# A change to a kernel

A Trainium2 kernel in raw Bass. Each change is traced through the code before it is run; then its result is given, and at the end why.

## The inputs

From the reference program:

~~~python
D_MODEL = 1024
BATCH = 1
SEQ = 1024
DEPTH = 2
GRID_W = 64
CTX_LEN = 256
CHUNK = 64
LN_EPS = 1e-5
GLA_WIDTH = D_MODEL // 2
GLA_HEADS = 4
GLA_DV = GLA_WIDTH // GLA_HEADS
GLA_DK = GLA_DV // 2
GLA_GATE_RANK = 16
GLA_GATE_NORM = 16.0
GLA_SIZES = (GLA_HEADS * GLA_DK, GLA_HEADS * GLA_DK, GLA_WIDTH, GLA_WIDTH, GLA_GATE_RANK, GLA_GATE_RANK)
GLA_COLS = sum(GLA_SIZES)
RWKV_WIDTH = D_MODEL // 2
RWKV_HEAD_DIM = 64
RWKV_HEADS = RWKV_WIDTH // RWKV_HEAD_DIM
RWKV_DECAY_RANK = 64
RWKV_ICLR_RANK = 64
RWKV_DECAY_SCALE = 0.6065306597
RWKV_GN_EPS = 64e-5
RWKV_SIZES = (RWKV_WIDTH, RWKV_WIDTH, RWKV_WIDTH, RWKV_WIDTH, RWKV_DECAY_RANK, RWKV_DECAY_RANK, RWKV_ICLR_RANK, RWKV_ICLR_RANK)
RWKV_COLS = sum(RWKV_SIZES)
EVEN_IN = GLA_COLS + RWKV_COLS
EVEN_OUT = GLA_WIDTH + RWKV_WIDTH
MLSTM_INNER = 2 * D_MODEL
MLSTM_HEADS = 4
MLSTM_DH = MLSTM_INNER // MLSTM_HEADS
QKV_BLOCK = 4
CONV_K = 3
kernel_name = 'hybrid_gla_rwkv7_mlstm_prefix_flow_block'
~~~

The reference program's inputs, by name, type and shape:

~~~text
x: float32 [1, 1024, 1024]
c: float32 [1, 1024]
ctx: float32 [1, 256, 1024]
c_ctx: float32 [1024]
mod_w: float32 [2, 1024, 3072]
mod_b: float32 [2, 3072]
ln_g: float32 [2, 1024]
ln_b: float32 [2, 1024]
e_w_in: float32 [1, 1024, 3872]
e_w_out: float32 [1, 1024, 1024]
gla_wa2_f: float32 [1, 16, 256]
gla_ba_f: float32 [1, 256]
gla_wa2_b: float32 [1, 16, 256]
gla_ba_b: float32 [1, 256]
gla_norm_g: float32 [1, 128]
rwkv_mu: float32 [1, 2304]
rwkv_w0_f: float32 [1, 512]
rwkv_ww2_f: float32 [1, 64, 512]
rwkv_w0_b: float32 [1, 512]
rwkv_ww2_b: float32 [1, 64, 512]
rwkv_a0_f: float32 [1, 512]
rwkv_wa2_f: float32 [1, 64, 512]
rwkv_a0_b: float32 [1, 512]
rwkv_wa2_b: float32 [1, 64, 512]
rwkv_k_k: float32 [1, 512]
rwkv_k_a: float32 [1, 512]
rwkv_r_k: float32 [1, 512]
rwkv_gn_g: float32 [1, 512]
rwkv_gn_b: float32 [1, 512]
o_w_in: float32 [1, 1024, 4096]
o_w_out: float32 [1, 2048, 1024]
ml_conv_w: float32 [1, 3, 3, 1, 2048]
ml_conv_b: float32 [1, 2048]
ml_wq: float32 [1, 512, 4, 4]
ml_wk: float32 [1, 512, 4, 4]
ml_wv: float32 [1, 512, 4, 4]
ml_wi_f: float32 [1, 6144, 4]
ml_bi_f: float32 [1, 4]
ml_wf_f: float32 [1, 6144, 4]
ml_bf_f: float32 [1, 4]
ml_wi_b: float32 [1, 6144, 4]
ml_bi_b: float32 [1, 4]
ml_wf_b: float32 [1, 6144, 4]
ml_bf_b: float32 [1, 4]
ml_norm_g: float32 [1, 2048]
ml_skip: float32 [1, 2048]
~~~

## The kernel

This version passes the check below. Parts that the changes do not touch are left out, as marked.

~~~python
from itertools import count as count_from
from contextlib import ExitStack, contextmanager
import numpy as np
import concourse.bass as bass
from concourse import mybir
F32 = mybir.dt.float32
F32R = mybir.dt.float32r
I32 = mybir.dt.int32
ALU = mybir.AluOpType
ACT = mybir.ActivationFunctionType
P = 128
D = 1024
# ... lines 13 to 23 left out
EPS_GN = 64e-5
# ... lines 25 to 85 left out
        self.eng, self.sem, self.n = eng, sem, 0
# ... lines 87 to 106 left out
V_GBA = V_MULR + 2
# ... lines 108 to 111 left out
GCOLS = 3 * D // GROUPS4
# ... lines 113 to 125 left out
def mod_columns(dve, G, bank, layer):
    src = G.PS[:, bank:bank + 2, :].rearrange("p a b -> p (a b)")[:, 0:GCOLS].rearrange("p (i g r) -> p g i r", g=GROUPS4, r=32)
# ... lines 128 to 138 left out
def front_phase(nc, A, G, xnat, hi, lo, w, wlr, win):
    with ExitStack() as ctx:
        def sb(n, s):
            return ctx.enter_context(nc.sbuf_tensor(n, s, F32))
# ... lines 143 to 145 left out
def front_program(nc, A, G, xnat, hi, lo, w, wlr, win, modw, modb, modrow, gates_sb, full, rows, c_rows, cols1):
# ... lines 147 to 153 left out
    sems = ("consts x_in c_in c_ps rows_in zeroed modb_in w0 w1 w2 w3 mod_k cols cols_sb cond_sb mod_ps mod_row vec_ps vec_sb gates_ps gate_row "
            "gate_ps gate_sb stored w_in small_in turned taken hi_ok lo_dve lo_pool")
    with phase(nc, sems) as (block, s):
# ... lines 157 to 163 left out
        def _(sp):
            def load(i):
                if i >= 4:
                    sp.wait_ge(s["mod_k"], i - 3)
                if i < KT:
                    sp.dma_start(ring[i % 4], A.mod_w[0, i * P:(i + 1) * P, 0:2 * D]).then_inc(ring_in[i % 4], 16)
                else:
                    k = 2 * (i - KT)
                    sp.dma_start(ring[i % 4].rearrange("p (k n) -> p k n", k=2),
                                 A.mod_w[0, k * P:(k + 2) * P, 2 * D:].rearrange("(k p) n -> p k n", p=P)).then_inc(ring_in[i % 4], 16)
            sp.dma_start(G.cst[:], A.consts[:, 0:G.ends[0]]).then_inc(s["consts"], 16)
            for i in range(KT):
                load(i)
            sp.dma_start(xnat[:, 0:CTXCH, :], A.ctx[0].rearrange("(c p) d -> p c d", p=P)).then_inc(s["x_in"], 16)
            sp.dma_start(xnat[:, CTXCH:NCH, :], A.x[0].rearrange("(c p) d -> p c d", p=P)).then_inc(s["x_in"], 16)
# ... lines 179 to 195 left out
        def _(pe):
# ... lines 197 to 214 left out
            pe.wait_ge(s["consts"], 16)
# ... lines 216 to 223 left out
            pe.wait_ge(s["x_in"], 32)
# ... lines 225 to 418 left out
def values_phase(nc, A, G, hi, lo, free, win, w, wh, wl, wvh, wvl, wlr):
# ... lines 420 to 424 left out
    sems = ("w_in0 w_in1 first_hi first_lo hi_ok lo_pool lr_ps lg_ok m_in0 m_in1 mod_k zeroed modb_in mod_row vec_ps vec_sb gate_ps gate_sb "
            "v_ps v_sb v_out0 v_out1 small step")
    with phase(nc, sems) as (block, s):
# ... lines 428 to 544 left out
def project_phase(nc, A, G, xnat, hi, lo, LW, LA):
    win = A.p["e_w_in"][0].rearrange("(k p) n -> p k n", p=P)
    with ExitStack() as ctx:
        def sb(n, s, t=F32):
            return ctx.enter_context(nc.sbuf_tensor(n, s, t))
# ... lines 550 to 556 left out
        with nc.sbuf_tensor("w_v_hi", [P, KT, 4 * P], F32R) as wvh, nc.sbuf_tensor("w_v_lo", [P, KT, 4 * P], F32R) as wvl:
# ... lines 558 to 586 left out
        sems = ("w_in0 w_in1 hi_ok lo_ok prod evicted mixed posted stored0 stored1 step consts lr_in k_in r_in v_in "
                "pp_ps by_act by_dve sq_ok c_ok ln_ok root e_ok pl_ok ready0 ready1 rk_ok kh_ok st0 st1 st_pl st_bonus pstep half_ok blk_st")
        with phase(nc, sems) as (block, s):
# ... lines 590 to 609 left out
            def _(sp):
# ... lines 611 to 613 left out
                def blocks_away(p, d):
                    sp.wait_ge(s["by_dve"], BY_DVE.index((f"blk{d}", p, 1)) + 1)
                    for i in range(2):
                        for k in range(4):
                            sp.dma_start(A.blk_d[2 * p + i, d, 10 * k:10 * k + 10].rearrange("b s t -> s b t"),
                                         blk[32 * k:32 * k + 32, 5 * i:5 * i + 5].rearrange("s c h t -> s (c h) t")).then_inc(s["blk_st"], 16)
# ... lines 620 to 625 left out
                def prep_io(n):
# ... lines 627 to 629 left out
                    if k == 1 and p:
                        blocks_away(p - 1, 1)
                    if k == 0:
                        if p == 0:
                            load_wab(0)
                        if p:
                            sp.wait_ge(s["kh_ok"], p)
                            sp.dma_start(K, A.v0_d[p - 1]).then_inc(s["v_in"], 16)
                            for i, (at, x) in enumerate(((S_AT, sg[1]), (S_BT, kk), (S_KT, kt[1]), (S_RT, rt[1]))):
# ... lines 639 to 644 stand in the diff
                            in_memory(sp, 2 + 4 * p)
                            sp.dma_start(K, A.k0_d[p]).then_inc(s["k_in"], 16)
                            in_memory(sp, 3 + 4 * p)
                            if p:
                                sp.wait_ge(s["rk_ok"], p)
                            sp.dma_start(R, A.r0_d[p]).then_inc(s["r_in"], 16)
# ... lines 651 to 658 left out
                sp.dma_start(G.cst_pair[:], A.consts[:, G.ends[2]:G.ends[3]]).then_inc(s["consts"], 16)
                for n in range(last + 1):
# ... lines 661 to 663 left out
                            sp.wait_ge(s["lo_ok"], n)
                        load_w(sp, n + 2, w_in[n % 2])
                    prep_io(n)
                    if n - 1 in STORED0:
                        made(sp, n - 1)
# ... lines 669 to 675 stand in the diff
                    sp.wait_ge(st[d], 4 * 64)
                sp.wait_ge(s["st_pl"], 64)
                sp.wait_ge(s["st_bonus"], 64)
                sp.wait_ge(s["blk_st"], 16 * 16 * 4)
            @block.tensor
            def _(pe):
# ... lines 682 to 713 left out
                for n in range(last + 1):
# ... lines 715 to 719 left out
                    for i in range(3):
# ... lines 721 to 723 left out
                        for name, p in PREP_PE.get((n, i), []):
                            if name == "w0":
                                pe.wait_ge(s["lr_in"], 64 * (p + 1))
                                if p == 0:
                                    pe.wait_ge(s["posted"], count(POSTED0, 0))
                                    pe.wait_ge(s["mixed"], 2)
                                    pe.wait_ge(s["consts"], 16)
# ... lines 731 to 743 left out
            def _(act):
# ... lines 745 to 754 left out
                def sigmoids(p, d):
                    if p:
                        act.wait_ge(st[d], 64 * p)
                    for name, dst, j in ((f"w{d}", sg[d], J_W0 + d), (f"a{d}", aa[d], J_A0 + d)):
                        for i in range(3):
# ... lines 760 to 762 left out
                            act.activation(dst[:, t], PS[:, bank, 0:m], ACT.Sigmoid, bias=col(p, j)).then_inc(s["by_act"], 1)
# ... lines 764 to 787 left out
                for n in range(last + 1):
# ... lines 789 to 793 left out
                    src = flat(PS, 3 * (n % 2))
                    if n in MIXED0:
# ... lines 796 to 798 left out
                        act.activation(raw[:, m % 2], src, ACT.Copy).then_inc(s["evicted"], 1)
                    else:
                        slot_free(act, n)
                        if kind == "gg":
                            act.activation(out(n), src, ACT.Silu).then_inc(s["evicted"], 1)
                        else:
                            act.activation(out(n), src, ACT.Copy, scale=0.125 if kind == "gq" else 1.0).then_inc(s["evicted"], 1)
# ... lines 806 to 921 left out
HC = NCH // 2
# ... lines 923 to 926 left out
def block32(k):
    return slice(32 * k, 32 * k + 32)
def rwkv_units(nc, A, G):
    with ExitStack() as ctx:
        def sb(n, s):
            return ctx.enter_context(nc.sbuf_tensor(n, s, F32))
# ... lines 933 to 936 left out
        G.cst_rwkv = sb("cst_rwkv", [P, G.ends[4] - G.ends[3]])
        U, Ut, tmp = sb("blocks", [P, 32, 32]), sb("blocks_t", [P, 32, 32]), sb("block_tmp", [P, 256])
        XQ, XE = sb("inv_first", [P, NCH, 64]), sb("inv_other", [P, NCH, 32])
        Y32, Y64 = sb("y32", [P, NCH, 32]), sb("y64", [P, NCH, 64])
        WU = [sb(f"wu{i}", [P, 4, P]) for i in range(2)]
        QT, GT, HS = sb("QT", [P, NCH, 2, P]), sb("GT", [P, NCH, 2, 64]), sb("HS", [P, NCH, 2, 64])
        Y, yc, sq = sb("Y_rwkv", [P, T]), sb("y_centered", [P, T]), sb("y_square", [P, T])
        S = sb("S_rwkv", [P, 2, NCH, 64])
        bonus, sG = sb("bonus_in", [P, T]), sb("sG_in", [P, T])
        PL, cols = sb("PL_all", [P, 4, 2, NCH]), sb("pair_cols_all", [P, 4, NPAIR])
# ... lines 947 to 953 stand in the diff
            return m // HC, m % NCH
        def half_chunks(n):
            return range(HC * n, HC * n + HC)
        def slots(n):
            return slice(HC * (n % 2), HC * (n % 2) + HC)
        def part(c, at, d=0, n=P):
            return C[:, c, at + P * d:at + P * d + n]
        def diag(d, n, k, j):
            return N[block32(k), 0, d, slots(n), :, block32(j)]
        def pieces(i):
            off, w = PIECES[i]
            return slice(off, off + w), w
        def out_bank(m):
# ... lines 967 to 972 stand in the diff
                    n, c = chunk(m)
# ... lines 974 to 984 stand in the diff
                def blocks_out(n):
                    def away(src, dst, sem):
                        for d in range(2):
                            sp.dma_start(dst[n, d].rearrange("b s t -> b (s t)"),
                                         src[64 * d:64 * d + 40].rearrange("b s t -> b (s t)")).then_inc(sem, 16)
                    sp.wait_ge(s["inv_ok"], n + 1)
                    away(U, A.inv_d, s["zu_st"])
                    sp.wait_ge(s["zt_ok"], n + 1)
# ... lines 993 to 1016 stand in the diff
                def store(p):
                    sp.wait_ge(s["fin"], 3 * (p + 1))
                    sp.dma_start(A.yT_d[p + 4], yc[:]).then_inc(s["st"], 16)
                def gla_in():
                    sp.dma_start(G.lg[:], A.lg_d).then_inc(s["gla_in"], 16)
                    for d in range(2):
                        sp.dma_start(G.wa2[16 * d:16 * d + 16, :, 64 * d:64 * d + 64],
# ... lines 1024 to 1032 stand in the diff
                for m in half_chunks(1):
                    load(m)
                extras(0)
                blocks_out(0)
                blocks_in(1)
                blocks_back(0)
                sp.wait_ge(s["wa_zero"], 1)
                gla_in()
                for n in range(HALVES):
                    if n + 2 < HALVES:
                        for m in half_chunks(n + 2):
                            sp.wait_ge(s["out_dve"], m - NCH + 1)
                            load(m)
# ... lines 1046 to 1048 left out
                    if n + 1 < HALVES:
                        blocks_out(n + 1)
                        if n + 2 < HALVES:
                            blocks_in(n + 2)
# ... lines 1053 to 1057 left out
            def _(pe):
# ... lines 1059 to 1067 left out
                def bx(m):
                    n, c = chunk(m)
                    pe.wait_ge(ld[c], 32 * (m // NCH + 1))
                    if m % HC == 0 and n >= 2:
                        pe.wait_ge(s["wu_sb"], HC * (n - 1))
                    elif m:
                        pe.wait_ge(s["bx_sb"], m)
                    scores(m, S_BT, 0).then_inc(s["bx_ps"], 1)
                def kx(m):
                    n, c = chunk(m)
                    if m % HC == 0 and n >= 2:
                        pe.wait_ge(s["out_dve"], HC * (n - 1))
                        pe.wait_ge(s["out_act"], HC * (n - 1))
                    elif m:
                        pe.wait_ge(s["kx_sb"], m)
                    scores(m, S_KT, 2).then_inc(s["kx_ps"], 1)
                def nat(m):
                    n, c = chunk(m)
                    if m:
                        pe.wait_ge(s["nat_sb"], m)
# ... lines 1088 to 1091 left out
                    last.then_inc(s["nat_ps"], 1)
                def z(m):
                    n, c = chunk(m)
                    pe.wait_ge(s["kx_sb"], m + 1)
                    pe.wait_ge(s["nat_sb"], m + 1)
                    if m:
                        pe.wait_ge(s["z_sb"], m)
                    for d in range(2):
                        for h in range(2):
                            last = pe.matmul(PS[:, 6, (2 * d + h) * 64:(2 * d + h + 1) * 64], AR[m % 2][:, h, d, 0],
# ... lines 1102 to 1110 stand in the diff
                        pe.wait_ge(s["wu_sb"], HC * n)
                    for j in range(HC):
                        for h in range(2):
                            i = 2 * j + h
                            c = slots(n).start + j
                            for b in range(2):
                                for d in range(2):
                                    k1, k2 = PAIRED[d][b]
                                    first = XQ[block32(k1), i, 32 * (k1 % 2):32 * (k1 % 2) + 32] if b == d else XE[block32(k1), i]
                                    last = pe.matmul(PS[block32(k2), 0, 32 * i:32 * i + 32], N[block32(k1), 0, d, c, h, block32(k2)],
                                                     first, start=True, stop=True)
                    last.then_inc(s["y32_ps"], 1)
                def d32(n):
                    pe.wait_ge(s["y32_sb"], n + 1)
                    for j in range(HC):
                        for h in range(2):
                            i = 2 * j + h
                            c = slots(n).start + j
                            for d in range(2):
                                k1, k2 = PAIRED[d][d]
                                last = pe.matmul(PS[block32(k2), 1, 32 * i:32 * i + 32], N[block32(k2), 0, d, c, h, block32(k2)],
                                                 Y32[block32(k2), i], start=True, stop=True)
                    last.then_inc(s["d32_ps"], 1)
                def t32(n):
                    if n + 1 == HALVES:
                        pe.wait_ge(s["out_dve"], HC * n)
                        pe.wait_ge(s["out_act"], HC * n)
                    for j in range(HC):
                        for h in range(2):
                            i = 2 * j + h
                            c = slots(n).start + j
                            for b in range(2):
                                for d in range(2):
                                    k1, k2 = PAIRED[d][b]
                                    last = pe.matmul(PS[block32(k1), 2, 32 * i:32 * i + 32], Y32[block32(k2), i],
                                                     N[block32(k2), 0, d, c, h, block32(k2)], start=True, stop=True)
                    last.then_inc(s["t32_ps"], 1)
                def y64(n):
                    pe.wait_ge(s["d32_sb"], n + 1)
                    for j in range(HC):
                        for h in range(2):
                            i = 2 * j + h
                            c = slots(n).start + j
                            for d in range(2):
                                r1, r2 = HALVED[d]
                                last = pe.matmul(PS[r2, 3 + i // 8, 64 * (i % 8):64 * (i % 8) + 64], N[r1, 0, d, c, h, r2],
                                                 XQ[r1, i], start=True, stop=True)
                    last.then_inc(s["y64_ps"], 1)
                def t64(n):
                    pe.wait_ge(s["y64_sb"], n + 1)
                    pe.wait_ge(s["t32_sb"], n + 1)
                    if n + 1 < HALVES:
                        pe.wait_ge(s["z_sb"], HC * (n + 2))
                    for j in range(HC):
# ... lines 1165 to 1172 left out
                def wu(m):
                    n, c = chunk(m)
                    if m % HC == 0:
                        pe.wait_ge(s["t64_dve"], n + 1)
                        pe.wait_ge(s["t64_act"], n + 1)
                    elif m % HC >= 2:
# ... lines 1179 to 1186 left out
                def out(m):
                    n, c = chunk(m)
                    pe.wait_ge(s["wu_sb"], m + 1)
                    pe.wait_ge(s["rk_sb"], m + 1)
# ... lines 1191 to 1307 left out
            def _(act):
                def nat(m):
                    n, c = chunk(m)
                    act.wait_ge(s["nat_ps"], m + 1)
                    act.activation(C[:, c, S_BT:S_RT], PS[:, 4, :], ACT.Copy)
                    act.activation(C[:, c, S_AT:S_BT], PS[:, 5, 0:2 * P], ACT.Copy)
                    act.activation(part(c, S_V), PS[:, 5, 2 * P:3 * P], ACT.Copy).then_inc(s["nat_sb"], 1)
                def y32(n):
                    act.wait_ge(s["y32_ps"], n + 1)
                    act.activation(Y32[:].rearrange("p i n -> p (i n)"), PS[:, 0, 0:32 * NCH], ACT.Copy).then_inc(s["y32_sb"], 1)
                def t32(n):
                    act.wait_ge(s["t32_ps"], n + 1)
                    for d in range(2):
                        for k1, k2 in PAIRED[d]:
                            last = act.activation(diag(d, n, k1, k2), PS[block32(k1), 2, 0:32 * NCH].rearrange("p (c h n) -> p c h n", h=2, n=32),
# ... lines 1323 to 1329 left out
                def wu(m):
# ... lines 1331 to 1333 left out
                    act.activation(WU[m % 2][:].rearrange("p u n -> p (u n)"), PS[:, m % HC % 2, :], ACT.Copy).then_inc(s["wu_sb"], 1)
# ... lines 1335 to 1346 left out
                def root(p, i):
                    t, w = pieces(i)
                    act.wait_ge(s["vr_ps"], 3 * p + i + 1)
                    act.activation(sq[:, t], PS[:, 7, 0:w], ACT.Ln, scale=1.0 / 64, bias=eps[:]).then_inc(s["vr_sb"], 1)
                    if i == 2:
                        act.wait_ge(s["vr_sb"], 3 * (p + 1))
# ... lines 1353 to 1358 stand in the diff
                def use_stage(n):
                    p = (n - 2) // 2 if n % 2 == 0 and n else None
                    t32(n)
                    t64(n)
                    wu(HC * n)
                    for j, m in enumerate(half_chunks(n)):
                        if j + 1 < HC:
                            wu(m + 1)
                        out(m)
                        if p is not None and 1 <= j <= 3:
                            square(p, j - 1)
                        if p is not None and j >= 3:
# ... lines 1371 to 1378 stand in the diff
                    else:
                        y32(n)
                    use_stage(n)
                for i in range(3):
                    square(3, i)
                for i in range(3):
                    root(3, i)
# ... lines 1386 to 1397 stand in the diff
                        pool.wait_ge(s["zt_st"], 32 * n)
                    step.link(pool.memset(U[:].rearrange("b s t -> b (s t)")[0:104, 0:32 * 32:33], 1.0))
                    for k in range(30, 0, -1):
                        w = 31 - k
                        prod = tmp[0:104, 0:k * w].rearrange("b (i j) -> b i j", i=k)
                        step.link(pool.tensor_tensor(prod, U[0:104, 0:k, k:k + 1].broadcast_to([104, k, w]),
                                                     U[0:104, k:k + 1, k + 1:32].broadcast_to([104, k, w]), ALU.mult))
                        ins = pool.tensor_tensor(U[0:104, 0:k, k + 1:32], U[0:104, 0:k, k + 1:32], prod, ALU.add)
                        if k > 1:
                            step.link(ins)
                        else:
                            step.publish(ins, s["inv_ok"], n + 1)
                    pool.tensor_copy(Ut[0:104], U[0:104].rearrange("b s t -> b t s")).then_inc(s["zt_ok"], 1)
            @block.vector
            def _(dve):
                step = Steps(dve, s["step"])
                def bx(m):
                    n, c = chunk(m)
                    dve.wait_ge(s["bx_ps"], m + 1)
# ... lines 1417 to 1420 left out
                    last.then_inc(s["bx_sb"], 1)
                def kx(m):
                    dve.wait_ge(s["kx_ps"], m + 1)
                    if m >= 2:
                        dve.wait_ge(s["z_ps"], m - 1)
                    for h in range(2):
                        last = dve.tensor_tensor(AR[m % 2][:, h].rearrange("p a b c -> p (a b c)"), PS[:, 2 + h, :], G.c("score"), ALU.mult)
                    last.then_inc(s["kx_sb"], 1)
                def rk(m):
                    n, c = chunk(m)
                    dve.wait_ge(s["kx_sb"], m + 1)
                    dve.tensor_tensor(RK_[:, c], AR[m % 2][:, :, 0, 1], AR[m % 2][:, :, 1, 1], ALU.add).then_inc(s["rk_sb"], 1)
                def z(m):
                    n, c = chunk(m)
                    dve.wait_ge(s["z_ps"], m + 1)
                    dve.tensor_copy(C[:, c, S_Z:S_AT], PS[:, 6, 0:2 * P]).then_inc(s["z_sb"], 1)
                def d32(n):
                    dve.wait_ge(s["d32_ps"], n + 1)
                    for d in range(2):
                        k1, k2 = PAIRED[d][d]
                        last = dve.tensor_copy(XQ[block32(k2), :, 32 * (k1 % 2):32 * (k1 % 2) + 32],
                                               PS[block32(k2), 1, 0:32 * NCH].rearrange("p (i n) -> p i n", n=32))
                    last.then_inc(s["d32_sb"], 1)
                def y64(n):
                    dve.wait_ge(s["y64_ps"], n + 1)
# ... lines 1446 to 1461 left out
                def chain(p, i):
                    dve.wait_ge(s["ch_ps"], CHAIN * p + i + 1)
                    for d in range(2):
                        c, c1 = ORDER[d][i], ORDER[d][i + 1]
                        last = dve.scalar_tensor_tensor(S[:, d, c1], PS[:, 7, 64 * d:64 * d + 64], PL[:, p, d, c:c + 1], HS[:, c, d],
# ... lines 1467 to 1489 left out
                def score_stage(n):
                    p = (n - 3) // 2 if n % 2 and n >= 3 else None
                    for j, m in enumerate(half_chunks(n)):
# ... lines 1493 to 1501 left out
                    z(HC * n + HC - 1)
                def use_stage(n):
# ... lines 1504 to 1510 left out
                        readout(p, 1)
                        readout(p, 2)
                    for j, m in enumerate(half_chunks(n)):
                        out(m)
                        if p is not None and j < 3:
# ... lines 1516 to 1524 stand in the diff
                        score_stage(n + 1)
                    use_stage(n)
                for i in range(CHAIN):
                    chain(3, i)
                for i in range(3):
# ... lines 1530 to 1534 left out
GLA_HEADS = 4
# ... lines 1536 to 1538 left out
def gla_units(nc, A, G):
    with ExitStack() as ctx:
        def sb(n, s):
            return ctx.enter_context(nc.sbuf_tensor(n, s, F32))
        wa2, lg, ba = G.wa2, G.lg, G.vc[:, V_GBA:V_GBA + GLA_HEADS]
# ... lines 1544 to 1548 left out
        KN, S = sb("gla_KN", [P, NCH, P]), sb("S_gla", [P, NCH, P])
# ... lines 1550 to 1553 left out
        eps = sb("eps_gla", [P, 1])
# ... lines 1555 to 1557 left out
        sems = ("zero s_zero eps_ok lgr_ok st_in0 st_in1 nat_in gv_in0 gv_in1 x_ps x_sb gate_ok log_ok sum_ok turned qd_ex kd_ex qd_ok kd_ok base_ps base_sb "
# ... lines 1559 to 1580 left out
        with phase(nc, sems) as (block, s):
# ... lines 1582 to 1584 left out
            def _(sp):
                def load_st(h):
                    for dst, src in ((q, A.gq_d), (k, A.gk_d)):
                        sp.dma_start(dst[0:64, h % 2], src[h // 2][rows(h % 2)]).then_inc(st_in[h % 2], 16)
# ... lines 1589 to 1621 left out
            def _(pe):
                def gates(h):
# ... lines 1624 to 1626 left out
                    for i, (off, m) in enumerate(PIECES):
# ... lines 1628 to 1632 left out
                        pe.matmul(PS[rows(1), prep_bank(i), 0:m], wa2[:, h, rows(1)], lgr[:, off:off + m], start=True, stop=True).then_inc(s["x_ps"], 1)
# ... lines 1634 to 1715 left out
                def readout(h):
                    if h == 0:
                        pe.wait_ge(s["zero"], 4)
                        pe.wait_ge(s["s_zero"], 1)
# ... lines 1720 to 1764 left out
            def _(act):
# ... lines 1766 to 1808 left out
                def far(h):
                    act.wait_ge(s["scored"], NLEV * h + 1)
                    if h == 0:
                        act.wait_ge(s["zero"], 2)
# ... lines 1813 to 1835 left out
                def root(h):
                    act.wait_ge(s["var_ps"], h + 1)
                    act.activation(sq[:], flat(PS, 3), ACT.Ln, scale=1.0 / P, bias=eps[:]).then_inc(s["ln_ok"], 1)
# ... lines 1839 to 1877 left out
            def _(pool):
                def backward(h):
# ... lines 1880 to 1883 left out
                    if h == 1:
                        pool.wait_ge(s["zero"], 4)
                    elif h:
                        pool.wait_ge(s["blk_sb"], 8 * (h - 1))
                    for j, dst in enumerate((q, k)):
                        for i, (lo, hi) in enumerate(TURNED):
                            if h or j or i:
                                pool.wait_ge(s["turned"], 4 * h + 2 * j + i)
                            pool.tensor_copy(dst[rows(1), h % 2, lo:hi], nat[rows(1), j, lo:hi][:, ::-1]).then_inc(s["turned"], 1)
# ... lines 1893 to 1904 left out
                pool.memset(AT[:, 0].rearrange("p d c t -> p (d c t)"), 0.0).then_inc(s["zero"], 1)
                pool.wait_ge(s["zero"], 1)
                pool.memset(AT[:, 1].rearrange("p d c t -> p (d c t)"), 0.0).then_inc(s["zero"], 1)
                pool.wait_ge(s["zero"], 2)
                pool.memset(qd[rows(1), :, 0], 0.0).then_inc(s["zero"], 1)
                pool.wait_ge(s["zero"], 3)
                pool.memset(qd[rows(0), :, 1], 0.0).then_inc(s["zero"], 1)
# ... lines 1912 to 1916 left out
            def _(dve):
# ... lines 1918 to 1994 left out
                dve.memset(eps[:], EPS_LN).then_inc(s["eps_ok"], 1)
                dve.memset(S[:, 0], 0.0).then_inc(s["s_zero"], 1)
# ... lines 1997 to 2030 left out
def out0_phase(nc, A, G, w_out, x_of, xnew, extra):
    with ExitStack() as ctx:
        def sb(n, s, t=F32):
            return ctx.enter_context(nc.sbuf_tensor(f"{n}0", s, t))
# ... lines 2035 to 2043 left out
        eps = sb("eps_ln", [P, 1])
# ... lines 2045 to 2047 left out
        sems = ("y_in0 y_in1 y_in2 y_in3 t_in0 t_in1 w_in0 w_in1 wh_ok wl_ok yh_ok yl_ok th_ok tl_ok row_in x_in0 x_in1 x_in2 used tile_used "
                "taken summed mean_ok root added stored step eps_ok extra_in")
        FIRST = 4
        with phase(nc, sems) as (block, s):
            w_in, t_in = [s["w_in0"], s["w_in1"]], [s["t_in0"], s["t_in1"]]
            y_in, x_in = [s[f"y_in{i}"] for i in range(4)], [s["x_in0"], s["x_in1"], s["x_in2"]]
# ... lines 2054 to 2059 left out
            def _(sp):
# ... lines 2061 to 2074 left out
                def finish(n):
                    sp.wait_ge(s["added"], n + 1)
                    sp.dma_start(A.x1_d[n], xnew[:, n]).then_inc(s["stored"], 16)
                    if n + 3 < NCH:
                        sp.wait_ge(s["summed"], n + 1)
                        sp.dma_start(x[:, n % 3], x_of(n + 3)).then_inc(x_in[n % 3], 16)
                for k in range(KT):
# ... lines 2082 to 2086 left out
                    if k == 3:
# ... lines 2088 to 2090 left out
                        for n in range(3):
                            sp.dma_start(x[:, n], x_of(n)).then_inc(x_in[n], 16)
# ... lines 2093 to 2132 left out
            def _(dve):
# ... lines 2134 to 2141 left out
                def norm(n):
                    i, rn = n % 2, r[:, n % 4]
                    dve.wait_ge(s["taken"], n + 1)
                    dve.wait_ge(x_in[n % 3], 16 * (n // 3 + 1))
# ... lines 2146 to 2154 left out
                dve.memset(eps[:], EPS_LN).then_inc(s["eps_ok"], 1)
# ... lines 2156 to 2170 left out
            def _(act):
# ... lines 2172 to 2175 left out
                def root(n):
# ... lines 2177 to 2179 left out
                    act.activation(rstd[:, n % 2, 0:1], mv[:, n % 2, 1:2], ACT.Sqrt, bias=eps[:]).then_inc(s["root"], 1)
# ... lines 2181 to 2212 left out
def out_phase(nc, A, G, layer, yT_d, w_out, n_k, tiles, x_of, xnew, store, extra=None):
    with ExitStack() as ctx:
        def sb(n, s, t=F32):
            return ctx.enter_context(nc.sbuf_tensor(f"{n}{layer}", s, t))
# ... lines 2217 to 2226 left out
        eps = sb("eps_ln", [P, 1])
# ... lines 2228 to 2230 left out
        sems = ("y_in0 y_in1 y_in2 w_in0 w_in1 wh_ok wl_ok yh_ok yl_ok yl_late row_in x_in0 x_in1 x_in2 used taken summed mean_ok root added "
# ... lines 2232 to 2236 left out
        with phase(nc, sems) as (block, s):
            stored, w_in = [s["stored0"], s["stored1"]], [s["w_in0"], s["w_in1"]]
            y_in, x_in = [s["y_in0"], s["y_in1"], s["y_in2"]], [s["x_in0"], s["x_in1"], s["x_in2"]]
# ... lines 2240 to 2250 left out
            def _(sp):
# ... lines 2252 to 2258 left out
                def finish(n):
                    sp.wait_ge(s["added"], n + 1)
                    sp.dma_start(store(tiles[n]), xnew[:, n % ring]).then_inc(stored[n % 2], 16)
                    if n + 3 < len(tiles):
                        sp.wait_ge(s["summed"], n + 1)
                        sp.dma_start(x[:, n % 3], x_of(tiles[n + 3])).then_inc(x_in[n % 3], 16)
                for g in range(len(groups)):
                    for k in range(n_k):
# ... lines 2267 to 2272 left out
                        if g == 0 and k == 3:
# ... lines 2274 to 2276 left out
                            for n in range(3):
                                sp.dma_start(x[:, n], x_of(tiles[n])).then_inc(x_in[n], 16)
# ... lines 2279 to 2310 left out
            def _(dve):
# ... lines 2312 to 2322 left out
                def norm(n):
                    i, rn = n % 2, r[:, n % 4]
                    dve.wait_ge(s["taken"], n + 1)
                    dve.wait_ge(x_in[n % 3], 16 * (n // 3 + 1))
# ... lines 2327 to 2337 left out
                dve.memset(eps[:], EPS_LN).then_inc(s["eps_ok"], 1)
# ... lines 2339 to 2350 left out
            def _(act):
# ... lines 2352 to 2362 left out
                def root(n):
# ... lines 2364 to 2366 left out
                    act.activation(rstd[:, n % 2, 0:1], mv[:, n % 2, 1:2], ACT.Sqrt, bias=eps[:]).then_inc(s["root"], 1)
# ... lines 2368 to 2392 left out
def mlstm_inputs(nc, A, G, B):
    TILES = NT1
    with ExitStack() as ctx:
        def sb(n, s, t=F32):
            return ctx.enter_context(nc.sbuf_tensor(n, s, t))
# ... lines 2398 to 2417 left out
        def high_part(eng, i, src=None):
            return eng.activation(wh[i][:], w[:, i] if src is None else src, ACT.Copy)
        def low_part(eng, i, src=None):
# ... lines 2421 to 2429 left out
        sems = ("zero w_in0 w_in1 hi_ok lo_ok bd_ok bdt_ps bdt_sb fold_ps fold_sb bqk_sb xm_ps xm_sb padded "
                "z_ps z_sb conv_ok xc_ok kh_ok kl_ok q_ps qh_ok ql_ok v_ps v_sb gate_ps gate_sb step z_st v_st0 v_st1 x_st0 x_st1 k_st q_st bias_in")
        with phase(nc, sems) as (block, s):
            w_in, v_st, x_st = [s["w_in0"], s["w_in1"]], [s["v_st0"], s["v_st1"]], [s["x_st0"], s["x_st1"]]
            @block.sync
            def _(sp):
                load_w(sp, 1, w_in[1])
                for t in range(TILES):
# ... lines 2438 to 2442 left out
                    sp.wait_ge(s["z_sb"], t + 1)
# ... lines 2444 to 2456 left out
                    if t == 0:
                        sp.wait_ge(s["zero"], 1)
# ... lines 2459 to 2468 left out
            def _(pe):
# ... lines 2470 to 2489 left out
                def z_part(t):
# ... lines 2491 to 2495 left out
                    last.then_inc(s["z_ps"], 1)
# ... lines 2497 to 2506 left out
                def q_part(t):
# ... lines 2508 to 2510 left out
                    pe.wait_ge(s["z_sb"], t + 1)
# ... lines 2512 to 2541 left out
            def _(act):
                def high(t):
                    act.wait_ge(w_in[t % 2], 32 * ((t + 1) // 2))
                    if t >= 2:
                        act.wait_ge(s["z_ps"], t - 1)
                        act.wait_ge(s["lo_ok"], t - 1)
                    high_part(act, t % 2).then_inc(s["hi_ok"], 1)
                def x_out(t):
# ... lines 2550 to 2553 left out
                    else:
                        act.wait_ge(s["zero"], 1)
# ... lines 2556 to 2565 left out
                for t in range(TILES):
# ... lines 2567 to 2569 left out
                    act.wait_ge(s["z_ps"], t + 1)
                    if t:
                        act.wait_ge(s["z_st"], 16 * t)
                    act.activation(sz, flat(PS, 3)[:, 0:SEQ], ACT.Silu).then_inc(s["z_sb"], 1)
# ... lines 2574 to 2601 left out
            def _(pool):
                for t in range(TILES):
                    if t + 1 < TILES:
                        pool.wait_ge(s["hi_ok"], t + 1)
                        if t:
                            pool.wait_ge(s["z_ps"], t)
# ... lines 2608 to 2615 left out
            def _(dve):
# ... lines 2617 to 2639 left out
                dve.memset(padl[:].rearrange("p a b -> p (a b)"), 0.0).then_inc(s["zero"], 1)
                dve.wait_ge(s["zero"], 1)
# ... lines 2642 to 2678 left out
def mlstm_heads(nc, A, G, B):
# ... lines 2680 to 2687 left out
    with ExitStack() as ctx:
        def sb(n, s, t=F32):
            return ctx.enter_context(nc.sbuf_tensor(n, s, t))
# ... lines 2691 to 2705 left out
        eps, bias = sb("eps_h", [P, 1]), B.bias
# ... lines 2707 to 2712 left out
        sems = ("zero x_ok l_ok a_ok ga_ok rows_ok gturned cols_ok m_st pcol_in floor_ok gstep gact_step "
                "row_in k_in0 k_in1 k_in2 k_in3 k_in4 q_in0 q_in1 v_in x_in z_in v_hi v_lo w_hi w_lo scored weighted even_done d_ok diag_ok av_ps av_sb mean_ok root normed "
                "turned skip_ok y_half y_ok step stored")
        with phase(nc, sems) as (block, s):
# ... lines 2717 to 2726 left out
            def _(sp):
                def load_k(h, g):
# ... lines 2729 to 2731 left out
                    for dst, src in ((KH, B.kh_d), (KL, B.kl_d)):
                        sp.dma_start(dst[:, :, t].bitcast(F32), src[h * 4:h * 4 + 4, :, t].rearrange("k p t -> p k t")).then_inc(k_in[g], 16)
# ... lines 2734 to 2946 left out
            def _(dve):
                step = Steps(dve, s["step"])
                gstep = Steps(dve, s["gstep"])
                def gates():
                    low, back = slice(0, 64), slice(64, 128)
# ... lines 2952 to 2976 left out
                def gate_columns():
                    for j, first in ((0, 0), (1, CTXCH)):
                        dve.wait_ge(s["gturned"], j + 1)
                        src = PS[:, 2 * j:2 * j + 2, 0:NCH * HEADS1].rearrange("p d (c h) -> p d c h", h=HEADS1)
# ... lines 2981 to 2996 left out
                def weigh(m, g, a):
# ... lines 2998 to 3001 left out
                    src = PS[:, 4 + x % 4, :].rearrange("p (j a t) -> p j a t", j=2, a=2)
# ... lines 3003 to 3099 left out
def build(nc, inputs, out):
    A = Names()
    A.p = inputs
    A.x, A.ctx, A.mod_w, A.consts = inputs["x"], inputs["ctx"], inputs["mod_w"], inputs["consts"]
    def scratch(name, shape):
        return nc.dram_tensor(name, shape, F32, kind="Internal").ap()
    A.gates_d = scratch("gates_d", (3, P, D))
    A.cols0_d = scratch("cols0_d", (4, P, NPAIR))
    A.cols1_d = scratch("cols1_d", (NT1, P, TILE_PARAMS))
    A.lg_d = scratch("lg_d", (32, T))
    A.yT_d = scratch("yT_d", (KT, P, T))
    A.x1_d = scratch("x1_d", (NCH, P, D))
    A.r0_d, A.k0_d, A.v0_d, A.g0_d = (scratch(n, (4, P, T)) for n in ("r0_d", "k0_d", "v0_d", "g0_d"))
    A.gq_d, A.gk_d, A.gg_d = scratch("gq_d", (2, P, T)), scratch("gk_d", (2, P, T)), scratch("gg_d", (4, P, T))
    A.blk_d, A.inv_d, A.invt_d = (scratch(n, (HALVES, 2, 40, 32, 32)) for n in ("blk_d", "inv_d", "invt_d"))
    A.in_d, A.pl_d, A.bonus_d = scratch("in_d", (4, NCH, P, S_V - S_AT)), scratch("pl_d", (4, P, 2 * NCH)), scratch("bonus_d", (4, P, T))
    A.gv_d = scratch("gv_d", (P, NCH, 4 * P))
    at, ends = const_layout()
    with ExitStack() as ctx:
        def sb(n, s):
            return ctx.enter_context(nc.sbuf_tensor(n, s, F32))
        G = Names()
        G.count = 0
        G.PS = ctx.enter_context(nc.psum_tensor("PS", [P, 8, 512], F32))
        G.ends = ends
        G.cst = sb("cst", [P, ends[0]])
# ... lines 3126 to 3136 left out
        G.c = const
        G.vc = sb("vc", [P, P])
        G.modc = sb("modc", [P, 2, 16, 2])
        with ExitStack() as early:
            G.cst_pair = early.enter_context(nc.sbuf_tensor("cst_pair", [P, G.ends[3] - G.ends[2]], F32))
            with nc.sbuf_tensor("LW", [P, T], F32) as LW, nc.sbuf_tensor("LA", [P, T], F32) as LA:
                with nc.sbuf_tensor("cond", [P, KT, 32], F32) as G.cond, nc.sbuf_tensor("xnat", [P, NCH, D], F32) as xnat:
                    with nc.sbuf_tensor("h0_hi", [P, KT, T], F32R) as hi, nc.sbuf_tensor("h0_lo", [P, KT, T], F32R) as lo:
                        project_phase(nc, A, G, xnat, hi, lo, LW, LA)
            G.cst0 = early.enter_context(nc.sbuf_tensor("cst0_gla", [P, G.ends[2] - G.ends[1]], F32))
            G.wa2 = early.enter_context(nc.sbuf_tensor("wa2", [32, GLA_HEADS, P], F32))
            G.lg = early.enter_context(nc.sbuf_tensor("lg", [32, T], F32))
            rwkv_units(nc, A, G)
            gla_units(nc, A, G)
        B = Names()
        G.cst_late = sb("cst_late", [P, G.ends[1] - G.ends[0]])
        B.gates, B.bias = sb("gates1", [P, LRT]), sb("gate_bias", [P, 1])
        with ExitStack() as c1:
            B.cols, B.wqkv, B.wg = (c1.enter_context(nc.sbuf_tensor(n, [P, NT1] + x, F32))
# ... lines 3156 to 3177 left out
        with nc.sbuf_tensor("xlast", [P, 2, D], F32) as xlast:
# ... lines 3179 to 3216 left out
~~~

## The check

Each version is built for the chip and then run in the instruction-level simulator with its race detector on. The run must end, and the outputs must be finite and agree with the reference within bounds. A version can fail by a data race, a semaphore race, a deadlock, NaN or inf, wrong values, a read of memory that it has not written, or a refusal by the build. The simulator fills memory that was never written with NaN and refuses most reads of bytes that still belong to an earlier tile.

## Change 1, to the kernel above

~~~diff
--- before.py
+++ after.py
@@ -639,6 +639,8 @@
                                 sp.wait_ge(ready[1], 4 * p - 3 + i)
                                 put(p - 1, 1, at, x)
                             blocks_away(p - 1, 0)
+                            if p == 4:
+                                blocks_away(3, 1)
                             sp.wait_ge(s["by_dve"], BY_DVE.index(("bonus", p - 1, 2)) + 1)
                             sp.dma_start(A.bonus_d[p - 1], khs).then_inc(s["st_bonus"], 16)
                         if p < 4:
@@ -669,7 +671,6 @@
                         sp.dma_start(dest(n - 1), out(n - 1)).then_inc(stored[STORED0.index(n - 1) % OUTS0], 16)
                 made(sp, last)
                 sp.dma_start(dest(last), out(last)).then_inc(stored[STORED0.index(last) % OUTS0], 16)
-                blocks_away(3, 1)
                 for i in range(OUTS0):
                     sp.wait_ge(stored[i], 16 * len(range(i, len(STORED0), OUTS0)))
                 for d in range(2):
@@ -947,7 +948,7 @@
         eps = sb("eps_gn", [P, 1])
         PS = G.PS
         loads = " ".join(f"ld{c}" for c in range(NCH))
-        sems = (loads + " consts once zero bx_ps bx_sb kx_ps kx_sb rk_sb nat_ps nat_sb z_ps z_sb rel_in inv_ok zt_ok zu_st zt_st x_in y32_ps y32_sb "
+        sems = (loads + " consts once zero u_zero s_zero bx_ps bx_sb kx_ps kx_sb rk_sb nat_ps nat_sb z_ps z_sb rel_in inv_ok zt_ok zu_st zt_st x_in dg_in0 dg_in1 y32_ps y32_sb "
                 "d32_ps d32_sb t32_ps t32_sb y64_ps y64_sb t64_ps t64_dve t64_act wu_ps wu_sb out_ps out_dve out_act "
                 "ch_ps ch_sb rd_ps rd_sb mn_ps mn_sb sq_ok vr_ps vr_sb rt_ok fin st gb_in wa_zero gla_in step inv_step")
         def chunk(m):
@@ -967,6 +968,17 @@
             return 2 + 2 * (m % HC % 2)
         with phase(nc, sems) as (block, s):
             ld = [s[f"ld{c}"] for c in range(NCH)]
+            def firsts_back(eng, n):
+                def back(dst, src, k):
+                    eng.dma_start(dst, src[10 * k:10 * k + 10].rearrange("b s t -> s b t")).then_inc(s["x_in"], 16)
+                for k in (2, 3):
+                    back(XQ[block32(k), :, 32 * (k - 2):32 * (k - 2) + 32], A.inv_d[n, 1], k)
+                back(XE[block32(1)], A.inv_d[n, 1], 1)
+                if n == 0:
+                    eng.wait_ge(s["zt_st"], 32)
+                for k in (0, 1):
+                    back(XQ[block32(k), :, 32 * k:32 * k + 32], A.invt_d[n, 0], k)
+                back(XE[block32(2)], A.invt_d[n, 0], 2)
             @block.sync
             def _(sp):
                 def load(m):
@@ -974,11 +986,8 @@
                     sp.dma_start(C[:, c, S_AT:S_V], A.in_d[n // 2, c]).then_inc(ld[c], 16)
                     sp.dma_start(C[:, c, S_V:S_ALL], A.v0_d[n // 2][:, c * CH:c * CH + CH]).then_inc(ld[c], 16)
                 def blocks_in(n):
-                    if n:
-                        sp.wait_ge(s["zt_ok"], n)
-                        sp.wait_ge(s["zu_st"], 32 * n)
-                    else:
-                        sp.wait_ge(s["zero"], 1)
+                    sp.wait_ge(s["zt_ok"], n)
+                    sp.wait_ge(s["zu_st"], 32 * n)
                     for d in range(2):
                         sp.dma_start(U[64 * d:64 * d + 40].rearrange("b s t -> b (s t)"),
                                      A.blk_d[n, d].rearrange("b s t -> b (s t)")).then_inc(s["rel_in"], 16)
@@ -993,24 +1002,18 @@
                     away(Ut, A.invt_d, s["zt_st"])
                 def blocks_back(n):
                     def back(dst, src, k):
-                        sp.dma_start(dst, src[10 * k:10 * k + 10].rearrange("b s t -> s b t")).then_inc(s["x_in"], 16)
+                        sp.dma_start(dst, src[10 * k:10 * k + 10].rearrange("b s t -> s b t")).then_inc(s[f"dg_in{n % 2}"], 16)
                     sp.wait_ge(s["bx_sb"], HC * (n + 1))
-                    if n:
-                        sp.wait_ge(s["y64_ps"], n)
-                    else:
-                        sp.wait_ge(s["zero"], 4)
                     sp.wait_ge(s["zu_st"], 32 * (n + 1))
-                    for k in (2, 3):
-                        back(XQ[block32(k), :, 32 * (k - 2):32 * (k - 2) + 32], A.inv_d[n, 1], k)
-                    back(XE[block32(1)], A.inv_d[n, 1], 1)
                     for k in range(4):
                         back(diag(0, n, k, k).rearrange("s c h t -> s (c h) t"), A.inv_d[n, 0], k)
                     sp.wait_ge(s["zt_st"], 32 * (n + 1))
-                    for k in (0, 1):
-                        back(XQ[block32(k), :, 32 * k:32 * k + 32], A.invt_d[n, 0], k)
-                    back(XE[block32(2)], A.invt_d[n, 0], 2)
                     for k in range(4):
                         back(diag(1, n, k, k).rearrange("s c h t -> s (c h) t"), A.invt_d[n, 1], k)
+                    if n == 0:
+                        return
+                    sp.wait_ge(s["y64_ps"], n)
+                    firsts_back(sp, n)
                 def extras(p):
                     sp.dma_start(bonus[:], A.bonus_d[p]).then_inc(s["gb_in"], 16)
                     sp.dma_start(sG[:], A.g0_d[p]).then_inc(s["gb_in"], 16)
@@ -1024,9 +1027,7 @@
                                      A.p["gla_wa2_" + "fb"[d]][0].rearrange("r (h c) -> r h c", c=64)).then_inc(s["gla_in"], 16)
                     sp.dma_start(G.cst0[:], A.consts[:, G.ends[1]:G.ends[2]]).then_inc(s["gla_in"], 16)
                 sp.dma_start(G.cst_rwkv[:], A.consts[:, G.ends[3]:G.ends[4]]).then_inc(s["consts"], 16)
-                load(0)
-                blocks_in(0)
-                for m in half_chunks(0)[1:]:
+                for m in half_chunks(0):
                     load(m)
                 sp.dma_start(PL[:].rearrange("p a d c -> p a (d c)"), A.pl_d.rearrange("a p n -> p a n")).then_inc(s["once"], 16)
                 sp.dma_start(cols[:], A.cols0_d.rearrange("a p j -> p a j")).then_inc(s["once"], 16)
@@ -1102,9 +1103,10 @@
                                              part(c, S_V + 64 * h, 0, 64), start=True, stop=True)
                     last.then_inc(s["z_ps"], 1)
                 def y32(n):
-                    pe.wait_ge(s["x_in"], 224 * (n + 1))
+                    pe.wait_ge(s["x_in"], 96 * (n + 1))
+                    pe.wait_ge(s[f"dg_in{n % 2}"], 128 * (n // 2 + 1))
                     if n == 0:
-                        pe.wait_ge(s["zero"], 4)
+                        pe.wait_ge(s["zero"], 1)
                     if n + 1 < HALVES:
                         pe.wait_ge(s["bx_sb"], HC * (n + 2))
                     else:
@@ -1353,6 +1355,10 @@
                         act.activation(sq[:], sq[:], ACT.Exp, scale=-0.5).then_inc(s["rt_ok"], 1)
                 def score_stage(n):
                     for j, m in enumerate(half_chunks(n)):
+                        if j == HC - 1 and n == 1:
+                            act.wait_ge(s["zero"], 1)
+                            act.wait_ge(s["zu_st"], 32)
+                            firsts_back(act, 0)
                         if j == HC - 1 and n:
                             y32(n - 1)
                         nat(m)
@@ -1371,8 +1377,11 @@
                             root(p, j - 3)
                     if p is not None:
                         root(p, 2)
+                act.wait_ge(s["u_zero"], 1)
+                for d in range(2):
+                    act.dma_start(U[64 * d:64 * d + 40].rearrange("b s t -> b (s t)"), A.blk_d[0, d].rearrange("b s t -> b (s t)")).then_inc(s["rel_in"], 16)
                 score_stage(0)
-                act.wait_ge(s["zero"], 4)
+                act.wait_ge(s["s_zero"], 2)
                 for n in range(HALVES):
                     if n + 1 < HALVES:
                         score_stage(n + 1)
@@ -1386,12 +1395,8 @@
             @block.gpsimd
             def _(pool):
                 step = Steps(pool, s["inv_step"])
-                pool.memset(U[:], 0.0).then_inc(s["zero"], 1)
                 pool.memset(XQ[:], 0.0).then_inc(s["zero"], 1)
-                pool.memset(eps[:], EPS_GN).then_inc(s["zero"], 1)
-                pool.memset(S[:], 0.0).then_inc(s["zero"], 1)
-                pool.memset(G.wa2[:], 0.0).then_inc(s["wa_zero"], 1)
-                pool.wait_ge(s["zero"], 4)
+                pool.wait_ge(s["zero"], 1)
                 for n in range(HALVES):
                     pool.wait_ge(s["rel_in"], 32 * (n + 1))
                     if n:
@@ -1516,9 +1521,13 @@
                             mean(p, j)
                         if n % 2 and n >= 3 and j < 3:
                             final((n - 3) // 2, j)
+                dve.memset(U[:], 0.0).then_inc(s["u_zero"], 1)
+                dve.memset(eps[:], EPS_GN).then_inc(s["s_zero"], 1)
+                dve.memset(S[:], 0.0).then_inc(s["s_zero"], 1)
+                dve.memset(G.wa2[:], 0.0).then_inc(s["wa_zero"], 1)
                 dve.wait_ge(s["consts"], 16)
                 score_stage(0)
-                dve.wait_ge(s["zero"], 4)
+                dve.wait_ge(s["s_zero"], 2)
                 dve.wait_ge(s["once"], 32)
                 for n in range(HALVES):
                     if n + 1 < HALVES:
~~~

### Trace

1. Hunks in order.
- `prep_io`: `blocks_away(3, 1)` now runs at `k == 0, p == 4`, before the bonus store. The call after the last store goes. Touches `by_dve`, `blk`, `blk_d`, `blk_st`.
- `sems`: adds `u_zero`, `s_zero`, `dg_in0`, `dg_in1`.
- New `firsts_back(eng, n)`: six DMAs into XQ and XE on `x_in`.
- `blocks_in`: loses its n = 0 arm.
- `blocks_back`: the diagonal DMAs count on `dg_in{n%2}`, and the `y64_ps` wait moves behind them.
- SP prologue: no `blocks_in(0)`.
- PE `y32`: waits `x_in` 96(n+1), `dg_in` 128(n//2+1), `zero` 1.
- ACT: `firsts_back(act, 0)`, the first U load on `rel_in`, `s_zero` 2.
- Pool: keeps only the XQ memset.
- DVE: memsets of U, eps, S and wa2.

2. `blocks_away(3, 1)`: is it called twice? Each call issues 2 × 4 DMAs of 16, so 128. The final wait is 16·16·4 = 1024, which is 8 calls. Pairs 0..3 at d = 0 give four, and d = 1 at `k == 1` for p = 1..3 gives three. The moved call is the eighth, so the old code cannot reach `k == 1` with p = 4. The count agrees.

3. Can that earlier wait hang? SP stops for `blk1` of pair 3 before storing n-1 and before the bonus store. Since `k == 1, p == 4` is never reached, this is the tail of the loop, where every weight load has already been issued ahead by `n + 2`. The phase's `stored0 stored1` semaphores suggest two output slots. The eviction of `last` then reuses the slot of last-2, whose store was issued one iteration earlier. The d = 0 blocks have already been sent, so DVE can reuse `blk`. Nothing printed makes `blk1` of pair 3 depend on `st_bonus` or a later store. The DVE body is left out, so a small doubt remains.

4. First load of U. DVE: `dve.memset(U[:], 0.0).then_inc(s["u_zero"], 1)`. ACT waits `u_zero` 1, then issues two DMAs: `rel_in` = 32. Pool waits `rel_in` 32 before its diagonal memset, so memset, DMA and Pool are chained. `Ut` is copied over 0:104 of U, all of which DVE zeroed. `blk_d` was drained at 1024 in the earlier phase. The act queue may issue plain DMAs.

5. `rel_in` from two queues. `blocks_in(1)` on SP waits `zt_ok` 1 and `zu_st` 32. Pool raises `zt_ok` only after passing `rel_in` 32, so the second pair cannot help meet the first wait. The remaining `blocks_in` calls are n + 2 and the explicit 1, so the removed n = 0 arm is not needed.

6. `firsts_back(act, 0)`. It waits `zero` 1 (XQ memset), `zu_st` 32, and later `zt_st` 32. Could half 1's stores fill these counts? `blocks_out(1)` needs `inv_ok` 2, which needs `rel_in` 64, issued after `zu_st` reached 32. For `zt_st`, Pool waits 32·n before n = 1's inverse. Both 32s mean half 0 has landed in DRAM. XE has no earlier writer.

7. Does ACT's stop there make a cycle? It is at score_stage(1), last j. The stores come from `blocks_out(0)`, preceded on SP by loads of halves 0 and 1 into ten different chunk slots, by `extras(0)`, and by `inv_ok` 1. Pool for n = 0 needs only `rel_in`, already issued by ACT. None of them waits for ACT's later `nat`. The old code stopped ACT at the same j for `y32_ps`. No cycle.

8. `x_in` counts. Six DMAs make 96. PE y32(0) waits 96; SP issues n = 1's six only after `y64_ps` 1, which PE raises after y32(0). y32(1) waits 192. Middle half n = 2: after `y64_ps` 2, total 288 = 96·3. Last half 7: 768. No mixed increments.

9. `dg_in` counts. Eight DMAs make 128. Half 0 uses `dg_in0` to 128, half 1 `dg_in1` to 128, half 2 `dg_in0` to 256. `blocks_back(1)` may run before y32(0) ends, but on the other semaphore. `blocks_back(2)` follows the `y64_ps` 1 wait at the end of `blocks_back(1)`, so PE is past its 128 wait. For half 7, `dg_in1` must reach 512 = 128·4, which its four halves give.

10. Diagonal writes now precede the `y64_ps` n wait. Are the old contents of N still being read? Half n uses `slots(n)` = n%2, last read by half n-2. `blocks_back(n)` waits `bx_sb` HC(n+1). PE's bx at the first chunk waits `wu_sb` HC(n-1), so every wu of half n-2 has been evicted, following its t64. Half n-1 uses the other slots. XQ and XE are still protected by `y64_ps` n.

11. XQ zero. PE y32(0) waits `zero` 1, the only increment left; DVE's d32 write follows PE. Every printed wait on this phase's `zero` is now 1, so none asks for the lost counts.

12. S, eps, wa2. Is PE, which no longer waits for S's memset, ordered with it? y32(0) waits `bx_sb` HC·2; the second half's bx runs in DVE's score_stage(1), after `dve.wait_ge(s["s_zero"], 2)`. So PE is past the S memset before any later read in its loop. ACT waits `s_zero` 2 before its loop, hence before `root` reads eps. SP waits `wa_zero` 1 before `gla_in`. DVE's own chain follows its wait.

13. Semaphores: 10 `ld` + 24 + 14 + 17 = 65, below the 256 on the core, of which some are reserved. No buffer grows, and DVE memsets of fp32 SBUF are plain operands.

14. The riskiest new access is the diagonal DMA into N ahead of `y64_ps`; it is closed by `pe.wait_ge(s["wu_sb"], HC * (n - 1))` through `bx_sb`. The moved `blocks_away(3, 1)` carries the remaining doubt of a hang in unprinted DVE lines. The forecast is a pass.

Verdict before the run: it passes the check (chance of passing: 84 in 100).

### Result

The version passed the check. It also gave the right result on a Trainium2 chip.

## Why change 1 passed

A near version failed with a semaphore race:

~~~text
SemaphoreRace: SP (I-5690) increments semaphore 220:x_in_3 from 1568 to 1584 and is not ordered after PE (I-9106)'s wait for it >= 1568, which can be met by SP (I-5666) (incremented it to 1360), SP (I-5667) (incremented it to 1376), SP (I-5668) (incremented it to 1392), SP (I-5669) (incremented it to 1408), SP (I-5671) (incremented it to 1424), SP (I-5672) (incremented it to 1440), SP (I-5673) (incremented it to 1456), SP (I-5674) (incremented it to 1472), SP (I-5676) (incremented it to 1488), SP (I-5677) (incremented it to 1504), SP (I-5678) (incremented it to 1520), SP (I-5679) (incremented it to 1536), SP (I-5680) (incremented it to 1552), SP (I-5681) (incremented it to 1568) and also by  [cut]
~~~

From that version to this one:

~~~diff
--- before.py
+++ after.py
@@ -949,5 +949,5 @@
         PS = G.PS
         loads = " ".join(f"ld{c}" for c in range(NCH))
-        sems = (loads + " consts once zero u_zero s_zero bx_ps bx_sb kx_ps kx_sb rk_sb nat_ps nat_sb z_ps z_sb rel_in inv_ok zt_ok zu_st zt_st x_in y32_ps y32_sb "
+        sems = (loads + " consts once zero u_zero s_zero bx_ps bx_sb kx_ps kx_sb rk_sb nat_ps nat_sb z_ps z_sb rel_in inv_ok zt_ok zu_st zt_st x_in dg_in0 dg_in1 y32_ps y32_sb "
                 "d32_ps d32_sb t32_ps t32_sb y64_ps y64_sb t64_ps t64_dve t64_act wu_ps wu_sb out_ps out_dve out_act "
                 "ch_ps ch_sb rd_ps rd_sb mn_ps mn_sb sq_ok vr_ps vr_sb rt_ok fin st gb_in wa_zero gla_in step inv_step")
@@ -1003,5 +1003,5 @@
                 def blocks_back(n):
                     def back(dst, src, k):
-                        sp.dma_start(dst, src[10 * k:10 * k + 10].rearrange("b s t -> s b t")).then_inc(s["x_in"], 16)
+                        sp.dma_start(dst, src[10 * k:10 * k + 10].rearrange("b s t -> s b t")).then_inc(s[f"dg_in{n % 2}"], 16)
                     sp.wait_ge(s["bx_sb"], HC * (n + 1))
                     sp.wait_ge(s["zu_st"], 32 * (n + 1))
@@ -1104,5 +1104,6 @@
                     last.then_inc(s["z_ps"], 1)
                 def y32(n):
-                    pe.wait_ge(s["x_in"], 224 * (n + 1))
+                    pe.wait_ge(s["x_in"], 96 * (n + 1))
+                    pe.wait_ge(s[f"dg_in{n % 2}"], 128 * (n // 2 + 1))
                     if n == 0:
                         pe.wait_ge(s["zero"], 1)
~~~

The easiest place to break is the semaphore behind the diagonal DMAs, because `blocks_back(n)` now issues them before `sp.wait_ge(s["y64_ps"], n)`. In the near version they counted on `x_in` with the six loads of `firsts_back`, and PE waited `224 * (n + 1)`.

The message names a wait for 1568 = 224·7, so half 6. Its fourteen listed SP increments run from 1344 to 1568: eight diagonals and six first blocks. I-5690, 1568 to 1584, is half 7's first diagonal DMA, since seven halves of fourteen DMAs make 1568 and `blocks_back` issues the diagonals first. Nothing orders it after PE's half 6 wait, or after the increments that this wait counts, so it could help meet that wait while a half 6 load is in flight. The race rule comes from the message; the Trainium skill's DMA page describes the same hazard for DMAs in flight that share a semaphore.

Here `.then_inc(s[f"dg_in{n % 2}"], 16)` moves the early DMAs off `x_in`. The remaining `x_in` increments of half n follow `y64_ps` n, hence PE's wait for half n-1. On one `dg_in`, half n follows half n-2. SP has already passed `y64_ps` n-1 in the previous call, and PE gives that only after y32(n-2). The early bytes in N are safe through `pe.wait_ge(s["wu_sb"], HC * (n - 1))` and SP's `bx_sb` wait.

The trace in hindsight. The forecast was right. Steps 8 and 9 decided it: `x_in` 96 per half, `dg_in` 128 per half on two parities, each later increment ordered behind PE's earlier wait. Step 10 closed the data side. One aside in step 9 is false, without harm: `blocks_back(1)` cannot run before y32(0) ends. It waits `zu_st` 64, so it must follow `blocks_out(1)`, and SP reaches that only after the loads of half 2 have waited for `out_dve` up to HC, which needs half 0's outputs. Recounted: 1024 = 8·128 on `blk_st`, 768 = 96·8, 512 = 128·4, and 65 semaphores. Step 3 rested on left-out DVE lines, and on a guess about output slots and weight loads; the pass settles in the simulator that the moved `blocks_away(3, 1)` neither hangs nor races, and the separate chip run gave the right result. The same loads explain why the message reports half 6: for n up to 5, SP waits for `out_dve` of all of half n before `blocks_out(n + 1)` and so before the diagonals of half n + 1, but at n = 6 `if n + 2 < HALVES` skips those waits, and half 7's diagonals lose that order.

To carry over. When some of a half's DMAs move ahead of the wait that held back all of them, check that their increments cannot help meet the consumer's earlier wait on the same semaphore, then check separately that the overwritten bytes have been read.
